# A change to a kernel

A Trainium2 kernel in Tile. Each change is traced through the code before it is run; then its result is given, and at the end why.

## The inputs

From the reference program:

~~~python
D_MODEL = 1024
BATCH = 1
SEQ = 1024
DEPTH = 2
GRID_W = 64
CTX_LEN = 256
HEAD_DIM = 64
D_MIX = D_MODEL
N_GROUPS = 4
GROUP_W = D_MIX // N_GROUPS
N_HEADS_G = GROUP_W // HEAD_DIM
CHUNK = 128
ROPE_PAIRS = HEAD_DIM // 4
ROPE_BASE = 10000.0
RWKV_W_LORA = 32
RWKV_A_LORA = 32
RWKV_G_LORA = 64
RWKV_SHIFT_W = 3 * GROUP_W + RWKV_W_LORA + RWKV_A_LORA + RWKV_G_LORA
RWKV_SPLIT = (GROUP_W, 2 * GROUP_W, 3 * GROUP_W, 3 * GROUP_W + RWKV_W_LORA, 3 * GROUP_W + RWKV_W_LORA + RWKV_A_LORA)
HYENA_EMB = 33
HYENA_BANDS = (HYENA_EMB - 1) // 2
HYENA_FFN = 64
HYENA_ORDER = 2
HYENA_FAST_DECAY = 0.3
HYENA_SLOW_DECAY = 1.5
HYENA_TARGET = 1e-2
D_FF = 2816
DEEPNORM_ALPHA = (2 * DEPTH) ** 0.25
DEEPNORM_BETA = (8 * DEPTH) ** -0.25
LN_EPS = 1e-5
GN_EPS = 1e-5
D_PROJ = sum(SPLIT_SIZES)
F32 = jnp.float32
kernel_name = 'hybrid_mlstm_hyena_retnet_rwkv7_prefix_dit'
~~~

## The kernel

This version passes the check below. Parts that the changes do not touch are left out, as marked.

~~~python
from contextlib import ExitStack
import math
import numpy as np
import concourse.bass as bass
import concourse.tile as tile
from concourse import mybir
from concourse._compat import with_exitstack
F32=mybir.dt.float32
F32R=mybir.dt.float32r
BF16=mybir.dt.bfloat16
ACTF=mybir.ActivationFunctionType
ALU=mybir.AluOpType
# ... lines 13 to 32 left out
def mr_consts():
# ... lines 34 to 36 left out
    mk=np.zeros((128,2,128),np.float32)
# ... lines 38 to 45 left out
    for ft in range(2):
# ... lines 47 to 54 left out
    D=np.zeros((128,4,128))
# ... lines 56 to 74 left out
def dft_consts(L):
# ... lines 76 to 79 left out
    F=np.zeros((128,3*nr,128)); I=np.zeros((128,3*nr,128))
# ... lines 81 to 120 left out
    def tt(s,out,a,b,op): s.e.tensor_tensor(out=out,in0=a,in1=b,op=op)
    def axpy(s,out,a,sc,b,op=ALU.add,tmp=None):
# ... lines 123 to 126 left out
def stage_a(K,E,x,H,CW,ptag):
# ... lines 128 to 144 left out
    T=p.tile([128,2,3,CW],F32,tag="hT",name="T"); U=p.tile([128,2,3,CW],F32,tag="hU",name="U")
# ... lines 146 to 155 left out
def fwd_slot(K,cs,dst_re,dst_im,slot,H,pre,pim,qre=None,qim=None):
    mm=K.nc.tensor.matmul; F,F0=cs
# ... lines 158 to 165 left out
def fft_conv(K,Ksp,x,out,H,CW):
    nc=K.nc; p=K.p_hy; tt=nc.vector.tensor_tensor; A=ALU
    E=Eng(nc,False)
    cs=dft_load(K,H*128,p,"F")
# ... lines 170 to 178 left out
        tt(out=Y[:,0,s0:s0+2],in0=t[:,0,:,0],in1=t[:,1,:,1],op=A.subtract)
        tt(out=Y[:,1,s0:s0+2],in0=t[:,0,:,1],in1=t[:,1,:,0],op=A.add)
# ... lines 181 to 183 left out
    mm=nc.tensor.matmul
# ... lines 185 to 201 left out
        tt(out=o[:,0],in0=BB[:,0],in1=BB[:,2],op=A.add); tt(out=o[:,0],in0=o[:,0],in1=BB[:,1],op=A.add)
        tt(out=o[:,1],in0=BB[:,0],in1=BB[:,2],op=A.subtract); tt(out=o[:,1],in0=o[:,1],in1=BB[:,3],op=A.subtract)
# ... lines 204 to 206 left out
    tt(out=g[:,0,:,0],in0=Br,in1=Rr,op=A.add); tt(out=g[:,1,:,0],in0=Bi,in1=Ri,op=A.subtract)
    tt(out=Hh[:,0],in0=Br,in1=Rr,op=A.subtract); tt(out=Hh[:,1],in0=Bi,in1=Ri,op=A.add)
# ... lines 209 to 214 left out
    tt(out=a[:,0,0],in0=BB[:,0],in1=BB[:,8],op=A.add); tt(out=a[:,0,1],in0=BB[:,0],in1=BB[:,8],op=A.subtract)
    tt(out=pq[:,0,0],in0=a[:,0,0],in1=BB[:,4],op=A.add); tt(out=pq[:,1,0],in0=a[:,0,0],in1=BB[:,4],op=A.subtract)
    tt(out=pq[:,0,1],in0=a[:,0,1],in1=BB[:,12],op=A.subtract); tt(out=pq[:,1,1],in0=a[:,0,1],in1=BB[:,12],op=A.add)
# ... lines 218 to 220 left out
    tt(out=uw[:,0],in0=g1r,in1=g3r,op=A.add); tt(out=uw[:,1],in0=g1r,in1=g3r,op=A.subtract)
    tt(out=uw[:,2],in0=g1i,in1=g3i,op=A.add); tt(out=uw[:,3],in0=g1i,in1=g3i,op=A.subtract)
    tt(out=o[:,0],in0=pq[:,0],in1=g2r,op=A.add); tt(out=o[:,2],in0=pq[:,0],in1=g2r,op=A.subtract)
    tt(out=o[:,1],in0=pq[:,1],in1=g2i,op=A.subtract); tt(out=o[:,3],in0=pq[:,1],in1=g2i,op=A.add)
    tt(out=o[:,0],in0=o[:,0],in1=uw[:,0],op=A.add); tt(out=o[:,2],in0=o[:,2],in1=uw[:,3],op=A.subtract)
    tt(out=a[:,0],in0=uw[:,1],in1=uw[:,2],op=A.subtract); tt(out=a[:,1],in0=uw[:,1],in1=uw[:,2],op=A.add)
    E.axpy(o[:,1],a[:,0],C8,o[:,1]); E.axpy(o[:,3],a[:,1],-C8,o[:,3])
    out(None,o.rearrange("p j q c -> p (j q) c"))
def hyena_filter(K,l,L,Ksp):
    nc=K.nc; p=K.p_hy; H=L//128; pf=K.p_hf
    FT,WIN=K.a['c_FT%d'%L],K.a['c_WIN%d'%L]
    cs=dft_load(K,L,pf,"F")
    TWO=6.28125; REM=float(2*math.pi-6.28125); MAG=float(1.5*2**23)
    CW=128
# ... lines 235 to 239 left out
    ft=p.tile([33,L],F32,tag="hAr",name="fft"); nc.sync.dma_start(ft,FT)
    h=pf.tile([64,L],F32,tag="fh",name="fh"); t1=p.tile([64,L],F32,tag="hE",name="ft1"); t2=p.tile([64,L],F32,tag="h2E",name="ft2")
    for st,(w,src) in enumerate(((w1,ft),(w2,h))):
# ... lines 243 to 254 left out
        for c0 in range(0,256,CW):
# ... lines 256 to 286 left out
        z_tokens(K,zc,NT,dram=K.D['hyx'][:,j*128:j*128+128],pad=False)
def hyena(K,l,pv,last):
# ... lines 289 to 292 left out
    for hf in range(2):
        c0=hf*128
# ... lines 295 to 310 left out
def seg_conv(k,dst,src,w,ctx=True):
# ... lines 312 to 318 left out
def rwkv_params(k,l,pv,p):
    nc=k.nc; tt=nc.vector.tensor_tensor
    c0=p.tile([128,7],F32,name="c0")
    tt(out=c0,in0=pv['mu0'],in1=pv['mu1'],op=ALU.add)
# ... lines 323 to 330 left out
def rwkv_front(k,l,pv,pvr,last):
    nc=k.nc; act=nc.scalar.activation; tt=nc.vector.tensor_tensor; mm=nc.tensor.matmul; D=k.D
    c0,G2=pvr; NL=1024 if last else 1280
    T5=lambda tag: k.p_tmp.tile([128,1280],F32,tag=tag,name=tag,bufs=2 if tag=="tmpA" else 1)
    for j in (6,2,3,4,5,0,1):
# ... lines 336 to 366 left out
        else:
# ... lines 368 to 372 left out
            for o,n in BLOCKS:
                if o>=NL: continue
                b=k.dbank(); mm(b[:,:n],k.bones,t[:,o:o+n],start=True,stop=True)
                tt(out=bv[:,o:o+n],in0=b[:,:n],in1=bv[:,o:o+n],op=ALU.mult)
            nc.vector.tensor_scalar(out=bv[:,:NL],in0=bv[:,:NL],scalar1=pv['nb'][:,6+ft:7+ft],scalar2=None,op0=ALU.add)
            store_fm(k,D['bv'][ft*128:ft*128+128],bv,False,NL)
def rwkv(K,l,pv,last,p1,p2):
    nc=K.nc; tt=nc.vector.tensor_tensor
    YF=p1.tile([128,10,4,64],F32,name="YF")
    W2=p1.tile([128,2,512],F32,name="W2"); nc.gpsimd.memset(W2,0.0)
    for i,(w,o) in enumerate((('rwkv_w2','rwkv_w0'),('rwkv_a2','rwkv_a0'))):
        nc.sync.dma_start(W2[i*64:i*64+32,i].rearrange("p (d c) -> p d c",d=2),K.a[w][l].rearrange("d p c -> p d c"))
        nc.sync.dma_start(W2[i*64+32:i*64+33,i],K.a[o][l:l+1].rearrange("o d c -> o (d c)"))
    TWA=p1.tile([128,1280],F32,name="TWA"); nc.sync.dma_start(TWA,K.D['twa'])
    rmask=p1.tile([128,2,128],F32,name="rmask"); nc.sync.dma_start(rmask,K.a['c_rwmask'])
    xl0=p1.tile([128,32,8],F32,name="xl0"); nc.sync.dma_start(xl0,K.a['c_xl0'])
    smask=p1.tile([128,8*65],F32,name="smask"); nc.gpsimd.memset(smask,1.0); nc.gpsimd.memset(smask.rearrange("p (a b) -> p a b",b=65)[:,:,0:1],0.0)
    kas=p1.tile([128,2,2,2],F32,name="kas")
    for a in range(2):
        r=slice(64,128) if a==0 else slice(0,64); o=slice(0,64) if a==0 else slice(64,128)
# ... lines 393 to 399 stand in the diff
    C=dict(AR=AR,XT=XT,YF=YF,W2=W2,TWA=TWA,rmask=rmask,xl0=xl0,smask=smask,kas=kas,p=p2,l=l,pv=pv,last=last,seen=set())
    NS=10
    st=[rwkv_prep(K,C,0)]
# ... lines 403 to 408 stand in the diff
            a,b={1:(8,9),6:(3,4),7:(2,5),8:(1,6),9:(0,7)}[s]
            sl=slice(a,b+1,b-a)
            group_norm(K,YF[:,sl],K.D['yw'].rearrange("(t p) c -> p t c",p=128)[:,sl],2,p2.tile([128,8,64],F32,tag="gq",name="gq"))
        if s+1<NS: rwkv_tail(K,C,st[s+1])
        if s+2<NS: st.append(rwkv_prep(K,C,s+2))
def rwkv_prep(K,C,s):
    nc=K.nc; act=nc.scalar.activation; tt=nc.vector.tensor_tensor; mm=nc.tensor.matmul; ts=nc.vector.tensor_scalar
    p=C['p']; pv=C['pv']; offs=(FWT[s]*128,BWT[s]*128); bank=K.dbank; A=ALU
# ... lines 417 to 419 left out
    for d in range(2):
        for q in range(2):
            r=slice(64,128) if q==0 else slice(0,64)
# ... lines 423 to 426 left out
    bb=[bank(),bank()]
    for d in range(2):
        for ft in range(2):
            o=slice(d*256+ft*128,d*256+ft*128+128)
            for i in range(2): mm(bb[i][:,o],C['W2'][:,i,o],C['TWA'][:,offs[d]:offs[d]+128],start=True,stop=True)
    act(out=lw[:,:,1:65],in_=bb[0].rearrange("p (a t) -> p a t",t=64),func=ACTF.Tanh,scale=0.5)
    act(out=As.rearrange("p d f t -> p (d f t)"),in_=bb[1],func=ACTF.Tanh,scale=0.5)
    ex=p.tile([128,8,65],F32,tag="cs",name="ex")[:,:,1:65]
    act(out=ex,in_=bb[0].rearrange("p (a t) -> p a t",t=64),func=ACTF.Exp)
# ... lines 436 to 438 left out
    cs=p.tile([128,8,65],F32,tag="cs",name="cs")
    nc.vector.tensor_tensor_scan(out=cs.rearrange("p a t -> p (a t)"),data0=C['smask'],data1=lw.rearrange("p a t -> p (a t)"),initial=0.0,op0=A.mult,op1=A.add)
    tt(out=lw,in0=cs,in1=cs[:,:,32:33].to_broadcast([128,8,65]),op=A.subtract)
# ... lines 442 to 446 left out
    for i,(a,b) in enumerate((((En,0),(Ep,64)),((Ep,64),(En,0)))):
        for d,(T,c) in enumerate((a,b)): act(out=io[:,i,d],in_=T[:,d,:,:,c],func=ACTF.Copy)
    v4=lambda t: t.rearrange("p f (c t) -> p f c t",t=64)
    ar=C['AR'][s%len(C['AR'])]; bk=p.tile([128,2,2,2,2,64],F32,tag="BK",name="bk")
# ... lines 451 to 457 stand in the diff
        if d==0: Wp,W,Wi=E[:,:,:,0:64],E[:,:,:,1:65],N[:,:,:,1:65]
        else: Wp,W,Wi=N[:,:,:,1:65],N[:,:,:,0:64],E[:,:,:,0:64]
        for q in range(2):
            r=slice(q*64,q*64+64)
# ... lines 462 to 464 left out
        for c in range(2):
            b=bank()
            for f in range(2): mm(b[:,f*256:f*256+256],bk[:,d,f,c].rearrange("p a t -> p (a t)"),ar[:,d,f,c].rearrange("p q a t -> p (q a t)"),start=True,stop=True)
            tt(out=G[:,d,c].rearrange("p f q t -> p (f q) t"),in0=b.rearrange("p (a t) -> p a t",a=4),in1=C['rmask'][:,d].unsqueeze(1).to_broadcast([128,4,128]),op=A.mult)
        for q in range(2):
            for blk in range(2):
                r=slice(q*64+blk*32,q*64+blk*32+32)
                src=G[r,d,:,:,q,blk*32:blk*32+32].rearrange("p c f t -> p (c f) t")
                if d==0: nc.vector.transpose(out=NB[r,0],in_=src)
                else: act(out=NB[r,1],in_=src,func=ACTF.Copy)
        b=bank()
# ... lines 476 to 493 left out
def rwkv_tail(K,C,P):
# ... lines 495 to 505 left out
    for u in range(4):
        c,f=u//2,u%2; o=slice(u*32,u*32+32)
        for q in range(2):
            lo=slice(q*64,q*64+32); hi=slice(q*64+32,q*64+64)
# ... lines 510 to 513 left out
    for u in range(4):
        o=slice(u*32,u*32+32)
        for q in range(2):
            lo=slice(q*64,q*64+32); hi=slice(q*64+32,q*64+64)
# ... lines 518 to 520 left out
    for q in range(2):
        lo=slice(q*64,q*64+32); hi=slice(q*64+32,q*64+64)
        act(out=XT[lo,0,:,hi],in_=bv[lo],func=ACTF.Copy)
        nc.vector.tensor_copy(out=XT[hi,1,:,lo],in_=bv[hi])
def rwkv_chain(K,C,P,Pn,s):
# ... lines 526 to 534 left out
    for i in range(2):
        for d in range(2):
# ... lines 537 to 543 left out
            U=p.tile([128,2,64],F32,tag="U%d"%d,name="U")
# ... lines 545 to 562 left out
    if need_y:
        for d in range(2):
            t=tiles[d]; Yv=YF[:,t].rearrange("p (f q) e -> p f q e",q=2)
            for q in range(2):
                bb=yb[q][:,d*128:d*128+128].rearrange("p (f e) -> p f e",f=2)
# ... lines 568 to 572 left out
def group_norm(K,Y,out_y,nt,sqt):
    nc=K.nc
    v=Y[:,0:nt]; h=Y.shape[2]; n=nt*h; th=lambda t: t[:,:n].rearrange("p (t h) -> p t h",h=h)
# ... lines 576 to 579 left out
    nc.vector.tensor_tensor(out=v,in0=v,in1=s.unsqueeze(3).to_broadcast([128,nt,h,64]),op=ALU.subtract)
# ... lines 581 to 584 left out
    nc.vector.tensor_tensor(out=q,in0=v,in1=r.unsqueeze(3).to_broadcast([128,nt,h,64]),op=ALU.mult)
    nc.sync.dma_start(out_y,q.rearrange("p t h d -> p t (h d)"))
def mlstm(K,l,GA,last,side=None):
    nc=K.nc; p=K.p_ml; tt=nc.vector.tensor_tensor; act=nc.scalar.activation; mm=nc.tensor.matmul
    A=ALU
    D=K.D
    C={n:p.tile(list(K.a['c_'+n].shape),F32,tag="mRU0" if n=="mdec" else "c"+n,name="c"+n) for n in ('J','msel','mdec','mbd')}
    for n in C: nc.sync.dma_start(C[n],K.a['c_'+n])
    identb=p.tile([128,128],BF16,name="identb"); nc.vector.tensor_copy(out=identb,in_=K.ident)
    mk=p.tile([128,2,128],F32,tag="mRU1",name="mk"); nc.sync.dma_start(mk,K.a['c_mmask'])
# ... lines 595 to 604 stand in the diff
    GT=p.tile([128,10,2,40],F32,tag="mCS",name="mGT")
    nc.gpsimd.memset(GT,0.0)
    s1=p.tile([128,10,2,4],F32,tag="mM",name="ms1"); s2=p.tile([128,10,2,4],F32,tag="mL",name="ms2"); s3=p.tile([128,10,2,4],F32,tag="mI",name="ms3")
    for d in range(2):
# ... lines 609 to 613 left out
        nc.vector.scalar_tensor_tensor(out=b_,in0=b_,scalar=1.0,in1=a_,op0=A.subtract,op1=A.subtract)
        tt(out=c_,in0=c_,in1=b_,op=A.subtract)
        o=32+4*d
        nc.vector.scalar_tensor_tensor(out=GT[:,:,d,o:o+4],in0=f,scalar=0.0,in1=c_,op0=A.min,op1=A.subtract)
        nc.vector.tensor_copy(out=GT[:,:,d,4*d:4*d+4],in_=gv[:,:,d,0])
    IG=p.tile([8,1280],F32,tag="mI",name="mIG"); LF=p.tile([8,1280],F32,tag="mL",name="mLF")
    for i0 in range(0,10,4):
        n=min(4,10-i0); b=K.mbank()
        for q in range(n):
            mm(b[0:40,q*128:q*128+128],GT[:,FWT[i0+q],0],K.ident,start=True,stop=False)
# ... lines 624 to 631 left out
    W=p.tile([72,1280],F32,tag="mA",name="mW"); nc.gpsimd.memset(W,0.0)
    tt(out=U,in0=B,in1=M[:,1:1281],op=A.subtract)
    tt(out=VO[0:8],in0=IG,in1=B,op=A.subtract)
    c3=lambda t: t.rearrange("p (c t) -> p c t",t=128)
    mprev=M[:,0:1280:128].unsqueeze(2); mnew=M[:,128:1281:128].unsqueeze(2); bl=c3(B)[:,:,127:128]
    tt(out=c3(W[0:8]),in0=c3(U),in1=mprev.to_broadcast([8,10,128]),op=A.add)
    e=p.tile([8,10,2],F32,name="me")
    tt(out=e[:,:,0:1],in0=bl,in1=mnew,op=A.subtract)
    tt(out=e[:,:,1:2],in0=e[:,:,0:1],in1=mprev,op=A.add)
    tt(out=c3(IG),in0=c3(VO[0:8]),in1=e[:,:,0:1].to_broadcast([8,10,128]),op=A.add)
# ... lines 642 to 645 left out
    b=K.mbank()
    for ft in range(2):
        for d in range(2): mm(b[:,(ft*2+d)*10:(ft*2+d)*10+10],C['mdec'][0:8,(ft*2+d)*128:(ft*2+d)*128+128],e[:,:,1],start=True,stop=True)
    act(out=DEC.rearrange("p a b c -> p (a b c)"),in_=b[:,0:40],func=ACTF.Copy)
    TM=p.tile([128,10,2,12],F32,name="mTM")
    b=K.mbank()
# ... lines 652 to 659 left out
    act(out=TM.rearrange("p a b c -> p (a b c)"),in_=b[:,0:240],func=ACTF.Copy)
    CS=p.tile([128,10,2,2,65],F32,tag="mCS",name="mCS")
    nc.gpsimd.memset(CS[:,FWT[0],:,0],0.0); nc.gpsimd.memset(CS[:,BWT[0],:,1],0.0)
    for i in range(9):
# ... lines 664 to 671 stand in the diff
            for h in range(4):
                p0=(h%2)*64
                mm(bv[p0:p0+64,h//2],kb[:,h],V[:,t,h],start=True,stop=True)
            for ft in range(2): nc.vector.scalar_tensor_tensor(out=CS[:,nx,ft,d],in0=CS[:,t,ft,d],scalar=DEC[:,ft,d,i:i+1],in1=bv[:,ft],op0=A.mult,op1=A.add)
# ... lines 676 to 683 left out
    nt=8 if last else 10
    for n,t in enumerate(range(nt)):
        iF,iB=FWT.index(t),BWT.index(t)
        if side: side(9+n)
        qt=qz[n%2]
        for h in range(2): nc.sync.dma_start(qt[h*64:h*64+64,:,h],K.D['mqk'][0:256,t*128:t*128+128].rearrange("(f h p) t -> h p f t",h=2,p=64)[h])
        SD=[];
        for d in range(2):
# ... lines 692 to 694 left out
            vo=VO[:,iF*128:iF*128+128] if d==0 else VOr[:,(9-iB)*128:(9-iB)*128+128]
            b=K.mbank()
            mm(b,vo,ru,start=True,stop=False)
            mm(b.rearrange("p (h i) -> p h i",h=4),identb,mmaskb[:,d].to_broadcast([128,4,128]),start=False,stop=True)
# ... lines 699 to 706 stand in the diff
        it=[K.mbank(),K.mbank()]
        for f in range(2):
            for h in range(2): mm(it[f][:,h*130:h*130+130],qt[:,f,h],CS[:,t,f].rearrange("p d c -> p (d c)"),start=True,stop=True)
        wi=TM[:,t,:,0:4].rearrange("p d (f q) -> p d f q",q=2)
        for f in range(2):
            tt(out=nv[:,:,f],in0=it[f][:,0:260].rearrange("p (h d c) -> p d h c",h=2,d=2),in1=wi[:,:,f].unsqueeze(3).to_broadcast([128,2,2,65]),op=A.mult)
        for d in range(2):
            b=K.mbank()
# ... lines 715 to 719 left out
        tt(out=dn,in0=dn,in1=TM[:,t,:,8:12].unsqueeze(3),op=A.max)
        nc.vector.reciprocal(out=dn,in_=dn)
        tt(out=NUM[:,:,:,0:64],in0=NUM[:,:,:,0:64],in1=dn.to_broadcast([128,2,4,64]),op=A.mult)
        tt(out=Y[:,t],in0=NUM[:,0,:,0:64],in1=NUM[:,1,:,0:64],op=A.add)
        if t%2: group_norm(K,Y[:,t-1:t+1],tm(K.D['ym'],10)[:,t-1:t+1],2,p.tile([128,8,64],F32,tag="mA",name="gq"))
def retention(K,l,last):
    nc=K.nc; p=K.p_rt; tt=nc.vector.tensor_tensor; act=nc.scalar.activation; mm=nc.tensor.matmul
    A=ALU; D=K.D
    C={n:p.tile(list(K.a['c_'+n].shape),F32,name="c"+n) for n in ('rD','rQD','rKD','rCD','rcos','rsin')}
# ... lines 729 to 745 left out
        tt(out=k2,in0=hv(KK_[:,t]).unsqueeze(2).to_broadcast([128,4,2,64]),in1=C['rKD'].unsqueeze(3).to_broadcast([128,4,2,64]),op=A.mult)
# ... lines 747 to 750 left out
        for q,T in ((slice(0,64),FWT),(slice(64,128),BWT)):
# ... lines 752 to 754 left out
    nt=8 if last else 10
    for t in range(nt):
# ... lines 757 to 759 left out
        T=p.tile([128,4,128],F32,tag="rT",name="rT",bufs=2)
        act(out=T.rearrange("p a b -> p (a b)"),in_=b,func=ACTF.Copy)
        q2=p.tile([128,4,2,64],F32,tag="rq2",name="q2",bufs=2)
        tt(out=q2,in0=hv(Q[:,t]).unsqueeze(2).to_broadcast([128,4,2,64]),in1=C['rQD'].unsqueeze(3).to_broadcast([128,4,2,64]),op=A.mult)
# ... lines 764 to 767 left out
        gr=[K.bank(),K.bank()]
        for h in range(4):
            p0=(h%2)*64; f=h//2
# ... lines 771 to 782 left out
def setup(k):
    nc,tc=k.nc,k.tc
    pc=k.p_c
    k.ident=pc.tile([128,128],F32,name="ident"); nc.sync.dma_start(k.ident,k.a['c_ident'])
    k.eps5=pc.tile([128,1],F32,name="eps5"); nc.gpsimd.memset(k.eps5,1e-5)
    k.eps12=pc.tile([128,1],F32,name="eps12"); nc.gpsimd.memset(k.eps12,1e-12)
def load_rows(k,specs,name,pool):
    nc=k.nc
    n=sum(s[2] for s in specs)
    st=k.p_st.tile([128,128],F32,tag="rowst",name="rowst")
# ... lines 793 to 811 left out
def params_ffn(k,l,pool):
    a=k.a
    return load_rows(k,[('cw',rows(a['ffn_conv_w'][l]),66),('cb',a['ffn_conv_b'][l:l+1].rearrange("o (j p) -> (o j) p",p=128),22)],"pvf%d"%l,pool)
def mod_cols(k,l,m0,pool,name,both):
    d=k.modrow[l]
    specs=[]
    for s in range(2 if both else 1):
        specs.append((s,d[s:s+1,m0*1024:(m0+2)*1024].rearrange("o (j p) -> (o j) p",p=128),16))
    o=load_rows(k,specs,name,pool)
    for s in o: k.nc.vector.tensor_scalar(out=o[s][:,8:16],in0=o[s][:,8:16],scalar1=1.0,scalar2=None,op0=ALU.add)
    return o
def ada_setup(k):
    nc=k.nc
    st=k.p_st.tile([128,128],F32,tag="rowst",name="rowst")
    nc.sync.dma_start(st[0:8],rows(k.a['c'])); nc.sync.dma_start(st[8:16],k.a['c_ctx'].rearrange("(j p) -> j p",p=128))
    b=k.bank(); nc.tensor.transpose(b[:,0:16],st[0:16],k.ident[0:16,0:16])
    k.sc=k.p_c.tile([128,8,2],F32,name="sc")
    nc.scalar.activation(out=k.sc.rearrange("p k s -> p s k"),in_=b[:,0:16].rearrange("p (s k) -> p s k",s=2),func=ACTF.Silu)
    k.modrow=[k.p_dram.tile([2,6144],F32,name="modrow%d"%l) for l in range(2)]
def ada(k,l,g,pool,bank=None,bufs=2,n=1):
    nc=k.nc; W=1024//n; w4=W//4
    for p in range(n):
        c0=g*1024+p*W
        ab=pool.tile([128,w4],F32,tag="adab",name="ab",bufs=1)
        for i in range(4): nc.sync.dma_start(ab[32*i:32*i+2],k.a['ada_b'][l:l+1,c0+i*w4:c0+i*w4+w4].to_broadcast([2,w4]))
        b=(bank or k.dbank)()
        for q in range(8):
            w=pool.tile([128,W],F32,tag="adaw",name="adaw",bufs=bufs)
            nc.sync.dma_start(w,k.a['ada_w'][l,q*128:q*128+128,c0:c0+W])
            for i in range(4): nc.tensor.matmul(b[32*i:32*i+2,0:w4],k.sc[:,q],w[:,i*w4:i*w4+w4],start=(q==0),stop=(q==7))
        for i in range(4):
# ... lines 843 to 857 stand in the diff
            ab=pool.tile([128,64],F32,tag="adab",name="ab",bufs=2)
# ... lines 859 to 865 stand in the diff
                nc.sync.dma_start(k.modrow[l][:,c0+j*64:c0+j*64+64],ab[r])
            if u+1<len(units): load(u+1)
    return step
def ln_stats(k,x):
    nc=k.nc; p=k.p_sm
    st=p.tile([128,2,6],F32,tag="bst",name="bst",bufs=3); mv=p.tile([128,4],F32,tag="bmv",name="bmv",bufs=6)
    for h in range(2): nc.vector.bn_stats(out=st[:,h],in_=x[:,h*512:h*512+512])
    nc.vector.bn_aggr(out=mv[:,0:2],in_=st)
# ... lines 874 to 880 left out
def to_u(k,t,x,mc,pool):
    nc=k.nc; c=slice(t*128,t*128+128)
    tm=pool.tile([128,8,128],F32,tag="tum",name="tum",bufs=1)
    for h in range(2):
        b=k.dbank()
        for q in range(4): nc.tensor.transpose(b[:,q*128:q*128+128],x[:,(h*4+q)*128:(h*4+q)*128+128],k.ident)
        for q in range(4):
            f=h*4+q
            if q<2: nc.vector.tensor_scalar(out=tm[:,f],in0=b[:,q*128:q*128+128],scalar1=mc[:,8+f:9+f],scalar2=mc[:,f:f+1],op0=ALU.mult,op1=ALU.add)
# ... lines 890 to 915 stand in the diff
    nc=k.nc
    w=load_w(k,k.a['w_in'][l,:,c0:c0+128].rearrange("(q p) c -> p q c",p=128),k.p_w,"w",[128,8,128],stbufs=1)
    z=k.p_z.tile([128,1283],F32,tag="z",name="z",bufs=2)
    for q in (0,1025,1282): nc.gpsimd.memset(z[:,q:q+1],0.0)
    for o,n in BLOCKS:
        if o==1024 and not ctx: continue
        b=k.dbank()
        mm3(k,b[:,:n],[((w[0][:,q],w[1][:,q]),(k.uh[:,q,o:o+n],k.ul[:,q,o:o+n])) for q in range(8)])
        oo=o+1 if o<1024 else o+2
        nc.scalar.activation(out=z[:,oo:oo+n],in_=b[:,:n],func=ACTF.Copy)
    return z
def gates(k,l,pool,pga):
    nc=k.nc
    st=pool.tile([128,8,16],F32,name="gst"); nc.sync.dma_start(st,k.a['w_in'][l,:,1024:1040].rearrange("(q p) c -> p q c",p=128))
    w1=pool.tile([128,8,32],F32R,name="gw1"); w2=pool.tile([128,8,16],F32R,name="gw2")
    nc.vector.tensor_copy(out=w1[:,:,0:16],in_=st)
    nc.vector.tensor_tensor(out=w1[:,:,16:32],in0=st,in1=w1[:,:,0:16],op=ALU.subtract)
    nc.vector.tensor_copy(out=w2,in_=st)
# ... lines 934 to 944 left out
def z_tokens(k,z,nt,dst=None,dram=None,pad=True):
    nc=k.nc
    off=lambda t:(t*128+1 if t<8 else t*128+2) if pad else t*128
    for t0 in range(0,nt,4):
        n=min(4,nt-t0); b=k.dbank()
        for q in range(n): nc.tensor.transpose(b[:,q*128:q*128+128],z[:,off(t0+q):off(t0+q)+128],k.ident)
        bv=b[:,0:n*128].rearrange("p (t c) -> p t c",c=128)
        if dram is None: nc.scalar.activation(out=dst(t0,n),in_=bv,func=ACTF.Copy)
        else:
            s=k.p_tmp.tile([128,4,128],F32,tag="ztok",name="ztok",bufs=2)
            nc.scalar.activation(out=s[:,:n],in_=bv,func=ACTF.Copy)
            for i,dr in enumerate(dram if isinstance(dram,list) else [dram]):
                w=dr.shape[1]; nc.sync.dma_start(dr[t0*128:(t0+n)*128].rearrange("(t p) c -> p t c",p=128),s[:,:n,i*w:i*w+w])
# ... lines 958 to 960 left out
        nc.sync.dma_start(dram[:,0:1024],t[:,1:1025])
        if n>1024: nc.sync.dma_start(dram[:,1024:1280],t[:,1026:1282])
    else: nc.sync.dma_start(dram[:,0:n],t[:,0:n])
def mix_out(k,l,pv,last,wo):
# ... lines 965 to 971 stand in the diff
            c=slice(g0*128,g0*128+256)
            y=po.tile([128,2,1024],F32,tag="yt",name="yt",bufs=1)
            for i,n in enumerate(('ym','yh','yr','yw')):
                nc.sync.dma_start(y[:,:,i*256:i*256+256],D[n][g0*128:g0*128+256].rearrange("(t p) c -> p t c",p=128))
            g=po.tile([128,4,2,256],F32,tag="gt",name="gt",bufs=1)
            for i,n in enumerate(('go','gr','gw','bv')):
                nc.sync.dma_start(g[:,i],D[n][:,c].rearrange("(f p) t -> p f t",p=128))
            for f2 in range(4):
                if f2%2==0: yT=po.tile([128,4,256],F32,tag="yT",name="yT",bufs=1)
                b=k.bank()
                for q in range(2):
                    for t in range(2): nc.tensor.transpose(b[:,q*256+t*128:q*256+t*128+128],y[:,t,(f2*2+q)*128:(f2*2+q)*128+128],k.ident)
                for q in range(2):
                    f=f2*2+q; ps=b[:,q*256:q*256+256]; ng,nb=pv['ng'][:,f:f+1],pv['nb'][:,f:f+1]
                    if f2<3: nc.scalar.activation(out=yT[:,f%4],in_=ps,func=ACTF.Identity,scale=ng,bias=nb)
                    else: nc.vector.scalar_tensor_tensor(out=yT[:,f%4],in0=ps,scalar=ng,in1=g[:,3,q],op0=ALU.mult,op1=ALU.add)
# ... lines 988 to 995 left out
        def out(t):
# ... lines 997 to 1000 left out
            xt=po.tile([128,1024],F32,tag="xt",name="xt",bufs=2); nc.sync.dma_start(xt,D['x'][c])
# ... lines 1002 to 1008 left out
def row_tiles(k,l,m,names,pool,both):
    nc=k.nc; o={}
    o['m']=[]
    for s in range(2 if both else 1):
        t=pool.tile([128,1024],F32,name="rm%d"%s); nc.sync.dma_start(t,k.modrow[l][s:s+1,m*1024+0:m*1024+1024].to_broadcast([128,1024])); o['m'].append(t)
    for q,n in zip('gb',names):
        t=pool.tile([128,1024],F32,name="r"+q); nc.sync.dma_start(t,k.a[n][l:l+1].to_broadcast([128,1024])); o[q]=t
    return o
def residual_tail(k,t,xt,m,bc,xdst,mc,pool,final=None):
    nc=k.nc; c=slice(t*128,t*128+128)
    nc.vector.scalar_tensor_tensor(out=xt,in0=xt,scalar=ALPHA,in1=m,op0=ALU.mult,op1=ALU.add)
    ln_apply(k,xt,xt)
    nc.gpsimd.tensor_tensor(out=xt,in0=xt,in1=bc['g'],op=ALU.mult)
    nc.gpsimd.tensor_tensor(out=xt,in0=xt,in1=bc['b'],op=ALU.add)
    if final is not None:
        nc.sync.dma_start(final[c],xt); return
    nc.sync.dma_start(xdst[c],xt)
    ln_apply(k,m,xt)
    to_u(k,t,m,mc,pool)
def ffn(k,l,last,out):
    nc=k.nc; a=k.a; tt=nc.vector.tensor_tensor
# ... lines 1030 to 1090 stand in the diff
    for n in ('ym','yh','yr','yw'): d[n]=dt(n,[1280,256])
    for n in ('go','gr','gw','bv'): d[n]=dt(n,[256,1280])
    d['x']=dt('x',[1280,1024]); d['x1']=dt('x1',[1280,1024])
    d['rqkv']=dt('rqkv',[1280,768]); d['hyx']=dt('hyx',[1280,768]); d['mqk']=dt('mqk',[512,1280]); d['mv']=dt('mv',[1280,256])
    w=d['wrk']=dt('wrk',[1024,1280]); d['wr']=w[0:256]; d['wv']=dt('wv',[1280,256]); d['wvf']=dt('wvf',[256,1280]); d['twa']=dt('twa',[128,1280])
# ... lines 1096 to 1098 left out
def open_u(k):
    k.ucm=k.tc.tile_pool(name="u",bufs=1,side="right"); pu=k.ucm.__enter__()
    k.uh=pu.tile([128,8,1280],F32R,name="uh"); k.ul=pu.tile([128,8,1280],F32R,name="ul")
def close_u(k):
    k.ucm.__exit__(None,None,None)
def ret_proj(k,l,pv,last):
    nc=k.nc; D=k.D; nfull=1024 if last else 1280
    for j in range(8):
        z=proj(k,l,1808+j*128,(not last) or 2<=j<6)
        if j<6: z_tokens(k,z,8 if (last and j<2) else 10,dram=D['rqkv'][:,j*128:j*128+128])
        else:
            nc.scalar.activation(out=z[:,1:1025 if last else 1282],in_=z[:,1:1025 if last else 1282],func=ACTF.Silu)
# ... lines 1111 to 1127 left out
def filters(k,l):
    with k.tc.tile_pool(name="hf",bufs=1,side="right") as k.p_hf, k.tc.tile_pool(name="hfy",bufs=1,side="right") as k.p_hy:
# ... lines 1130 to 1136 left out
def layer(k,l,out):
    nc=k.nc; last=l==1
    D=k.D=k.Ds[l]; k.Dn=k.Ds[l+1] if not last else None
    with ExitStack() as es:
        P=lambda **kw: es.enter_context(k.tc.tile_pool(**kw))
        pl=P(name="pl",bufs=1)
        pv=params_mix(k,l,pl)
        with ExitStack() as ed:
            P2=lambda **kw: ed.enter_context(k.tc.tile_pool(**kw))
            k.p_w=P2(name="w",bufs=1); k.p_z=P2(name="z",bufs=1); k.p_tmp=P2(name="tmp",bufs=1)
            pg=P2(name="pg",bufs=1)
            pvr=rwkv_params(k,l,pv,pg)
            k.bones=pg.tile([128,128],F32,name="bones"); nc.sync.dma_start(k.bones,k.a['c_bones'])
            k.sum16=pg.tile([32,16],F32,name="sum16"); nc.sync.dma_start(k.sum16,k.a['c_sum16'])
            GA=gates(k,l,pg,pl)
            hyena_proj(k,l,pv,last)
            if l>0: filters(k,l)
            ret_proj(k,l,pv,last)
            with k.tc.tile_pool(name="hy",bufs=1,side="right") as k.p_hy:
                hyena(k,l,pv,last)
            rwkv_front(k,l,pv,pvr,last)
            with k.tc.tile_pool(name="rt",bufs=1,side="right") as k.p_rt:
                retention(k,l,last)
            mlstm_proj(k,l,pv,last)
        close_u(k)
        psum(k,cbank=2,ybank=2,dbank=2,mbank=2)
# ... lines 1163 to 1175 stand in the diff
    ffn(k,l,last,out)
@with_exitstack
def tile_backbone(ctx,tc,aps,out):
    k=K(); k.nc=nc=tc.nc; k.tc=tc; k.a=aps
    P=lambda **kw: ctx.enter_context(tc.tile_pool(**kw))
    k.p_dram=P(name="dr",bufs=1,space=bass.MemoryType.DRAM)
    k.p_c=P(name="c",bufs=1); k.p_sm=P(name="sm",bufs=2); k.p_st=P(name="st",bufs=1)
    k.psum_es=None; psum(k,bank=5,dbank=3)
# ... lines 1184 to 1187 left out
    with tc.tile_pool(name="pre",bufs=1) as pre:
        for g in range(2): ada(k,0,g,pre,bufs=6)
        mc=mod_cols(k,0,0,pre,"mcs",True)
        for t in range(10):
            xt=pre.tile([128,1024],F32,tag="x",name="xt",bufs=3); c=slice(t*128,t*128+128)
            nc.sync.dma_start(xt,aps['x'][0,c] if t<8 else aps['ctx'][0,(t-8)*128:(t-8)*128+128])
            nc.sync.dma_start(k.Ds[0]['x'][c],xt)
# ... lines 1195 to 1214 left out
~~~

## The check

Each version is built for the chip and then run in the instruction-level simulator with its race detector on. The run must end, and the outputs must be finite and agree with the reference within bounds. A version can fail by a data race, a semaphore race, a deadlock, NaN or inf, wrong values, a read of memory that it has not written, or a refusal by the build. The simulator fills memory that was never written with NaN and refuses most reads of bytes that still belong to an earlier tile. Tile gives a tile its slot at its first write; tiles of one tag take their slots in the order in which the code first writes them, while other ready work may be reordered; a deadlock over slots is found when the kernel is built.

## Change 1, to the kernel above

~~~diff
--- before.py
+++ after.py
@@ -393,7 +393,7 @@
         nc.gpsimd.memset(kas[o,a],0.5)
         nc.vector.tensor_scalar(out=kas[r,a,0],in0=pv['ka'][r],scalar1=0.5,scalar2=None,op0=ALU.mult)
         nc.vector.tensor_scalar(out=kas[r,a,1],in0=pv['ka'][r],scalar1=-0.5,scalar2=1.0,op0=ALU.mult,op1=ALU.add)
-    AR=[p1.tile([128,2,2,2,2,2,64],F32,name="AR%d"%i) for i in range(3 if l else 2)]
+    AR=[p1.tile([128,2,2,2,2,2,64],F32,name="AR%d"%i) for i in range(3)]
     for t in AR: nc.gpsimd.memset(t[64:128,:,:,:,0],0.0); nc.gpsimd.memset(t[0:64,:,:,:,1],0.0)
     XT=[p1.tile([128,2,4,128],F32,name="XT%d"%i) for i in range(2)]
     for t in XT: nc.gpsimd.memset(t,0.0)
@@ -403,6 +403,7 @@
     rwkv_inverse(K,C,st[0]); rwkv_tail(K,C,st[0])
     st.append(rwkv_prep(K,C,1))
     for s in range(NS):
+        yield
         if s+1<NS: rwkv_inverse(K,C,st[s+1])
         rwkv_chain(K,C,st[s],st[s+1] if s+1<NS else None,s)
         if s==1 and not last or s>5:
@@ -451,7 +452,7 @@
     for a in range(2):
         for ft in range(2): act(out=bk[:,:,ft,:,a],in_=As[:,:,ft].rearrange("p d (c t) -> p d c t",t=64),func=ACTF.Identity,scale=C['kas'][:,a,0,ft:ft+1],bias=C['kas'][:,a,1,ft:ft+1])
         for d in range(2): tt(out=bk[:,d,:,:,a],in0=bk[:,d,:,:,a],in1=v4(rkk[:,d,4-2*a:6-2*a]),op=A.mult)
-    G=p.tile([128,2,2,2,2,128],F32,tag="G",name="G",bufs=2); bt=p.tile([128,2,2,2,2,64],F32,tag="BKT",name="bt",bufs=3 if C["l"] else 2)
+    G=p.tile([128,2,2,2,2,128],F32,tag="G",name="G",bufs=2); bt=p.tile([128,2,2,2,2,64],F32,tag="BKT",name="bt",bufs=3)
     NB=p.tile([128,2,4,32],F32,tag="NB",name="NB")
     for d in range(2):
         E,N=Ep[:,d],En[:,d]
@@ -595,10 +596,12 @@
     mmaskb=p.tile([128,2,1,128],BF16,name="mmaskb")
     nc.gpsimd.tensor_copy(out=mmaskb[:,:,0],in_=mk)
     cmask8=p.tile([8,1280],F32,tag="mA",name="cmask8"); nc.gpsimd.memset(cmask8,1.0); nc.gpsimd.memset(cmask8[:,0:1280:128],0.0)
-    kT=p.tile([128,2,1280],F32,name="mk")
+    def keys(t):
+        kT=p.tile([128,2,128],F32,tag="mk",name="mk",bufs=4)
+        nc.sync.dma_start(kT,K.D['mqk'][256:512,t*128:t*128+128].rearrange("(f p) t -> p f t",p=128))
+        return kT
     V=p.tile([128,10,4,65],F32,name="mV"); nc.gpsimd.memset(V[:,:,:,64:65],1.0)
     for t in range(10): nc.sync.dma_start(V[:,t,:,0:64],D['mv'][t*128:t*128+128].rearrange("p (h d) -> p h d",h=4))
-    for f in range(2): nc.sync.dma_start(kT[:,f],D['mqk'][256+f*128:384+f*128])
     gb=p.tile([128,16],F32,name="mgb"); nc.sync.dma_start(gb,K.a['mlstm_gate_b'][l:l+1].rearrange("o a h -> o (a h)").to_broadcast([128,16]))
     gv=GA.rearrange("p t (d q h) -> p t d q h",d=2,q=2)
     tt(out=GA,in0=GA,in1=gb.unsqueeze(1).to_broadcast([128,10,16]),op=A.add)
@@ -664,8 +667,8 @@
         if side: side(i)
         for d,T in ((0,FWT),(1,BWT)):
             t,nx=T[i],T[i+1]
-            b=K.mbank()
-            for ft in range(2): nc.tensor.transpose(b[:,ft*128:ft*128+128],kT[:,ft,t*128:t*128+128],K.ident)
+            b=K.mbank(); kT=keys(t)
+            for ft in range(2): nc.tensor.transpose(b[:,ft*128:ft*128+128],kT[:,ft],K.ident)
             kb=p.tile([128,4,64],F32,tag="mI" if d==0 else "mL",name="kb")
             tt(out=kb,in0=b[:,0:256].rearrange("p (h d) -> p h d",h=4),in1=TM[:,t,d,4:8].unsqueeze(2).to_broadcast([128,4,64]),op=A.mult)
             b=K.mbank(); bv=b[:,0:130].rearrange("p (f c) -> p f c",f=2)
@@ -699,8 +702,8 @@
             D=p.tile([128,4,128],F32,tag="mI" if d==0 else "mL",name="D")
             act(out=D.rearrange("p h i -> p (h i)"),in_=b,func=ACTF.Exp)
             SD.append(D)
-        gr=K.mbank()
-        for f in range(2): mm(gr[:,f*256:f*256+256],kT[:,f,t*128:t*128+128],qt[:,f].rearrange("p h t -> p (h t)"),start=True,stop=True)
+        gr=K.mbank(); kT=keys(t)
+        for f in range(2): mm(gr[:,f*256:f*256+256],kT[:,f],qt[:,f].rearrange("p h t -> p (h t)"),start=True,stop=True)
         for D in SD: tt(out=D,in0=gr.rearrange("p (h i) -> p h i",h=4),in1=D,op=A.mult)
         NUM=p.tile([128,2,4,65],F32,tag="mM",name="NUM")
         nv=NUM.rearrange("p d (f q) c -> p d f q c",q=2)
@@ -843,15 +846,15 @@
             r=slice(32*i,32*i+2)
             nc.vector.tensor_tensor(out=ab[r],in0=ab[r],in1=b[r,0:w4],op=ALU.add)
             nc.sync.dma_start(k.modrow[l][:,c0+i*w4:c0+i*w4+w4],ab[r])
-def ada_steps(k,todo,pool,bank):
+def ada_steps(k,todo,pool,bank,ns):
     nc=k.nc; units=[(l,g*1024+p*256) for l,g in todo for p in range(4)]; w={}
     def load(u):
         l,c0=units[u]; w[u]=[]
-        for h in range(2):
-            t=pool.tile([128,4,256],F32,tag="adaw",name="adaw",bufs=2); w[u].append(t)
-            nc.sync.dma_start(t,k.a['ada_w'][l,h*512:h*512+512,c0:c0+256].rearrange("(q p) c -> p q c",p=128))
+        for h in range(4):
+            t=pool.tile([128,2,256],F32,tag="adaw",name="adaw",bufs=2); w[u].append(t)
+            nc.sync.dma_start(t,k.a['ada_w'][l,h*256:h*256+256,c0:c0+256].rearrange("(q p) c -> p q c",p=128))
     def step(i):
-        a,b=(i*len(units)+18)//19,((i+1)*len(units)+18)//19
+        a,b=((j*len(units)+ns-1)//ns for j in (i,i+1))
         for u in range(a,b):
             if u==0: load(0)
             l,c0=units[u]
@@ -859,7 +862,7 @@
             for j in range(4): nc.sync.dma_start(ab[32*j:32*j+2],k.a['ada_b'][l:l+1,c0+j*64:c0+j*64+64].to_broadcast([2,64]))
             ps=bank()
             for q in range(8):
-                for j in range(4): nc.tensor.matmul(ps[32*j:32*j+2,0:64],k.sc[:,q],w[u][q//4][:,q%4,j*64:j*64+64],start=(q==0),stop=(q==7))
+                for j in range(4): nc.tensor.matmul(ps[32*j:32*j+2,0:64],k.sc[:,q],w[u][q//2][:,q%2,j*64:j*64+64],start=(q==0),stop=(q==7))
             for j in range(4):
                 r=slice(32*j,32*j+2)
                 nc.vector.tensor_tensor(out=ab[r],in0=ab[r],in1=ps[r,0:64],op=ALU.add)
@@ -890,26 +893,27 @@
             else: nc.scalar.activation(out=tm[:,f],in_=b[:,q*128:q*128+128],func=ACTF.Identity,scale=mc[:,8+f:9+f],bias=mc[:,f:f+1])
     nc.scalar.activation(out=k.uh[:,:,c],in_=tm,func=ACTF.Copy)
     nc.gpsimd.tensor_tensor(out=k.ul[:,:,c],in0=tm,in1=k.uh[:,:,c],op=ALU.subtract)
-def split(k,h,lo,st,pool_lo=False):
+def split(k,h,lo,st):
     k.nc.scalar.activation(out=h,in_=st,func=ACTF.Copy)
-    (k.nc.gpsimd if pool_lo else k.nc.vector).tensor_tensor(out=lo,in0=st,in1=h,op=ALU.subtract)
+    k.nc.vector.tensor_tensor(out=lo,in0=st,in1=h,op=ALU.subtract)
 def mm3(k,ps,pairs):
     n=len(pairs); mm=k.nc.tensor.matmul
     for i,((lh,ll),(rh,rl)) in enumerate(pairs):
         mm(ps,lh,rh,start=(i==0),stop=False)
         mm(ps,lh,rl,start=False,stop=False)
         mm(ps,ll,rh,start=False,stop=(i==n-1))
-def load_w(k,src,pool,tag,shape,stbufs=2,bufs=2,pool_lo=False):
-    st=pool.tile(shape,F32,tag="wst",name="wst",bufs=stbufs); k.nc.sync.dma_start(st,src)
+def load_w(k,src,stpool,tag,shape,stbufs=2,bufs=2,pool=None):
+    pool=pool or stpool
+    st=stpool.tile(shape,F32,tag="wst",name="wst",bufs=stbufs); k.nc.sync.dma_start(st,src)
     h=pool.tile(shape,F32R,tag=tag+"h",name=tag+"h",bufs=bufs); lo=pool.tile(shape,F32R,tag=tag+"l",name=tag+"l",bufs=bufs)
-    split(k,h,lo,st,pool_lo)
+    split(k,h,lo,st)
     return h,lo
 def load_wo(k,l,pool):
     wo=[[pool.tile([128,1024],F32R,name="wo%d%d"%(q,i)) for i in range(2)] for q in range(8)]
     for q in range(8):
         for c in range(4):
             cs=slice(c*256,c*256+256)
-            st=pool.tile([128,256],F32,tag="wst",name="wst",bufs=4); k.nc.sync.dma_start(st,k.a['w_out'][l,q*128:q*128+128,cs])
+            st=pool.tile([128,256],F32,tag="wst",name="wst",bufs=3); k.nc.sync.dma_start(st,k.a["w_out"][l,q*128:q*128+128,cs])
             split(k,wo[q][0][:,cs],wo[q][1][:,cs],st)
     return wo
 def proj(k,l,c0,ctx):
@@ -965,7 +969,7 @@
     nc=k.nc; D=k.D; tt=nc.vector.tensor_tensor
     nt=8 if last else 10
     with ExitStack() as es:
-        po=es.enter_context(k.tc.tile_pool(name="po",bufs=1))
+        po=es.enter_context(k.tc.tile_pool(name="po",bufs=1,side="right"))
         mc=mod_cols(k,l,3,po,"mc3",not last)
         bc=row_tiles(k,l,2,('ln1_g','ln1_b'),po,not last)
         def prep(g0):
@@ -1030,61 +1034,61 @@
     T=1024 if last else 1280; nt=T//128
     blocks=BLOCKS[:2] if last else BLOCKS
     with ExitStack() as es:
-        pf=es.enter_context(k.tc.tile_pool(name="pf",bufs=1))
+        pf=es.enter_context(k.tc.tile_pool(name="pf",bufs=1,side="right"))
         facc=pf.tile([128,nt,1024],F32,name="facc")
-        with ExitStack() as e2:
-            pw=e2.enter_context(k.tc.tile_pool(name="fw",bufs=1))
-            pv=params_ffn(k,l,pw)
-            NF=22; PART=2
-            for p0 in range(0,NF,PART):
-                gs=[];wd=[]
-                for f in range(p0,p0+PART):
-                    wa=load_w(k,a['ffn_w_up'][l,:,f*128:f*128+128].rearrange("(q p) c -> p q c",p=128),pw,"w",[128,8,128])
-                    wb=load_w(k,a['ffn_w_up'][l,:,2816+f*128:2816+f*128+128].rearrange("(q p) c -> p q c",p=128),pw,"w",[128,8,128])
-                    z=pw.tile([128,1283],F32,tag="fz",name="fz",bufs=1)
-                    for q in (0,1025,1282): nc.gpsimd.memset(z[:,q:q+1],0.0)
-                    for o,n in blocks:
-                        b=k.dbank()
-                        mm3(k,b[:,:n],[((wa[0][:,q],wa[1][:,q]),(k.uh[:,q,o:o+n],k.ul[:,q,o:o+n])) for q in range(8)])
-                        oo=o+1 if o<1024 else o+2
-                        nc.scalar.activation(out=z[:,oo:oo+n],in_=b[:,:n],func=ACTF.Copy)
-                    bb=[]
-                    for o,n in blocks:
-                        b=k.bank(); bb.append(b)
-                        mm3(k,b[:,:n],[((wb[0][:,q],wb[1][:,q]),(k.uh[:,q,o:o+n],k.ul[:,q,o:o+n])) for q in range(8)])
-                    n=1281 if not last else 1024
-                    c=pw.tile([128,1281],F32,tag="fc",name="fc",bufs=2)
-                    cw=lambda i: pv['cw'][:,i*22+f:i*22+f+1]
-                    nc.vector.tensor_scalar(out=c[:,:n],in0=z[:,1:1+n],scalar1=cw(1),scalar2=pv['cb'][:,f:f+1],op0=ALU.mult,op1=ALU.add)
-                    nc.vector.scalar_tensor_tensor(out=c[:,:n],in0=z[:,0:n],scalar=cw(0),in1=c[:,:n],op0=ALU.mult,op1=ALU.add)
-                    nc.vector.scalar_tensor_tensor(out=c[:,:n],in0=z[:,2:2+n],scalar=cw(2),in1=c[:,:n],op0=ALU.mult,op1=ALU.add)
-                    nc.scalar.activation(out=c[:,:n],in_=c[:,:n],func=ACTF.Silu)
-                    gh=pw.tile([128,T],F32R,tag="gh",name="gh",bufs=3); gl=pw.tile([128,T],F32R,tag="gl",name="gl",bufs=3)
-                    for b,(o,m) in zip(bb,blocks):
-                        oo=o if o<1024 else o+1
-                        tt(out=c[:,oo:oo+m],in0=c[:,oo:oo+m],in1=b[:,:m],op=ALU.mult)
-                        nc.scalar.activation(out=gh[:,o:o+m],in_=c[:,oo:oo+m],func=ACTF.Copy)
-                        tt(out=gl[:,o:o+m],in0=c[:,oo:oo+m],in1=gh[:,o:o+m],op=ALU.subtract)
-                    gs.append((gh,gl))
-                    wd.append(load_w(k,a['ffn_w_down'][l,f*128:f*128+128,:],pw,"wd",[128,1024]))
-                for t in range(nt):
-                    for i in range(2):
-                        b=k.bank()
-                        mm3(k,b,[((g[0][:,t*128:t*128+128],g[1][:,t*128:t*128+128]),(w[0][:,i*512:i*512+512],w[1][:,i*512:i*512+512])) for g,w in zip(gs,wd)])
-                        d=facc[:,t,i*512:i*512+512]
-                        if p0==0: nc.vector.tensor_copy(out=d,in_=b)
-                        else: tt(out=d,in0=d,in1=b,op=ALU.add)
-        po=es.enter_context(k.tc.tile_pool(name="fo",bufs=1))
-        bc=row_tiles(k,l,5,('ln2_g','ln2_b'),po,not last)
-        mc=None if last else mod_cols(k,l+1,0,po,"mc0",True)
-        if not last:
-            for g in range(2,6): ada(k,l+1,g,po,bank=k.bank,bufs=4)
-        for t in range(nt):
-            c=slice(t*128,t*128+128); s=0 if t<8 else 1
-            xt=po.tile([128,1024],F32,tag="xt",name="xt",bufs=2); nc.sync.dma_start(xt,k.D['x1'][c])
-            m=facc[:,t]
-            tt(out=m,in0=m,in1=bc['m'][s],op=ALU.mult)
-            residual_tail(k,t,xt,m,bc,k.Dn['x'] if not last else None,None if last else mc[s],po,final=out if last else None)
+        pg=es.enter_context(k.tc.tile_pool(name="fg",bufs=1,side="right"))
+        ew=ExitStack(); pw=ew.enter_context(k.tc.tile_pool(name="fw",bufs=1))
+        pv=params_ffn(k,l,pw)
+        NF=22; PART=2
+        for p0 in range(0,NF,PART):
+            gs=[];wd=[]
+            for f in range(p0,p0+PART):
+                wa=load_w(k,a['ffn_w_up'][l,:,f*128:f*128+128].rearrange("(q p) c -> p q c",p=128),pw,"w",[128,8,128])
+                wb=load_w(k,a['ffn_w_up'][l,:,2816+f*128:2816+f*128+128].rearrange("(q p) c -> p q c",p=128),pw,"w",[128,8,128])
+                z=pw.tile([128,1283],F32,tag="fz",name="fz",bufs=1)
+                for q in (0,1025,1282): nc.gpsimd.memset(z[:,q:q+1],0.0)
+                for o,n in blocks:
+                    b=k.dbank()
+                    mm3(k,b[:,:n],[((wa[0][:,q],wa[1][:,q]),(k.uh[:,q,o:o+n],k.ul[:,q,o:o+n])) for q in range(8)])
+                    oo=o+1 if o<1024 else o+2
+                    nc.scalar.activation(out=z[:,oo:oo+n],in_=b[:,:n],func=ACTF.Copy)
+                bb=[]
+                for o,n in blocks:
+                    b=k.bank(); bb.append(b)
+                    mm3(k,b[:,:n],[((wb[0][:,q],wb[1][:,q]),(k.uh[:,q,o:o+n],k.ul[:,q,o:o+n])) for q in range(8)])
+                n=1281 if not last else 1024
+                c=pw.tile([128,1281],F32,tag="fc",name="fc",bufs=2)
+                cw=lambda i: pv['cw'][:,i*22+f:i*22+f+1]
+                nc.vector.tensor_scalar(out=c[:,:n],in0=z[:,1:1+n],scalar1=cw(1),scalar2=pv['cb'][:,f:f+1],op0=ALU.mult,op1=ALU.add)
+                nc.vector.scalar_tensor_tensor(out=c[:,:n],in0=z[:,0:n],scalar=cw(0),in1=c[:,:n],op0=ALU.mult,op1=ALU.add)
+                nc.vector.scalar_tensor_tensor(out=c[:,:n],in0=z[:,2:2+n],scalar=cw(2),in1=c[:,:n],op0=ALU.mult,op1=ALU.add)
+                nc.scalar.activation(out=c[:,:n],in_=c[:,:n],func=ACTF.Silu)
+                gh=pg.tile([128,T],F32R,tag="gh",name="gh",bufs=3); gl=pg.tile([128,T],F32R,tag="gl",name="gl",bufs=3)
+                for b,(o,m) in zip(bb,blocks):
+                    oo=o if o<1024 else o+1
+                    tt(out=c[:,oo:oo+m],in0=c[:,oo:oo+m],in1=b[:,:m],op=ALU.mult)
+                    nc.scalar.activation(out=gh[:,o:o+m],in_=c[:,oo:oo+m],func=ACTF.Copy)
+                    tt(out=gl[:,o:o+m],in0=c[:,oo:oo+m],in1=gh[:,o:o+m],op=ALU.subtract)
+                gs.append((gh,gl))
+                wd.append(load_w(k,a['ffn_w_down'][l,f*128:f*128+128,:],pw,"wd",[128,1024],pool=pg))
+            end=p0+PART>=NF
+            if end:
+                ew.close(); po=es.enter_context(k.tc.tile_pool(name="fo",bufs=1))
+                bc=row_tiles(k,l,5,('ln2_g','ln2_b'),po,not last)
+                mc=None if last else mod_cols(k,l+1,0,po,"mc0",True)
+            for t in range(nt):
+                if end:
+                    xt=po.tile([128,1024],F32,tag="xt",name="xt",bufs=2); nc.sync.dma_start(xt,k.D['x1'][t*128:t*128+128])
+                for i in range(2):
+                    b=k.bank()
+                    mm3(k,b,[((g[0][:,t*128:t*128+128],g[1][:,t*128:t*128+128]),(w[0][:,i*512:i*512+512],w[1][:,i*512:i*512+512])) for g,w in zip(gs,wd)])
+                    d=facc[:,t,i*512:i*512+512]
+                    if p0==0: nc.vector.tensor_copy(out=d,in_=b)
+                    else: tt(out=d,in0=d,in1=b,op=ALU.add)
+                if end:
+                    s=0 if t<8 else 1; m=facc[:,t]
+                    nc.gpsimd.tensor_tensor(out=m,in0=m,in1=bc['m'][s],op=ALU.mult)
+                    residual_tail(k,t,xt,m,bc,k.Dn['x'] if not last else None,None if last else mc[s],po,final=out if last else None)
 def scratch(k,l):
     d={}
     dt=lambda n,s: k.p_dram.tile(s,F32,name="%s_%d"%(n,l))
@@ -1163,13 +1167,15 @@
         with ExitStack() as ew:
             with ExitStack() as er:
                 R=lambda **kw: er.enter_context(k.tc.tile_pool(bufs=1,side="right",**kw))
-                p1=R(name="r1"); p2=R(name="r2"); pa=R(name="pa") if l==0 else None
+                p1=R(name="r1"); p2=R(name="r2"); pa=R(name="pa")
                 with k.tc.tile_pool(name="ml",bufs=1) as k.p_ml:
-                    rwkv(k,l,pv,last,p1,p2)
-                    side=ada_steps(k,((0,2),(0,3),(0,4),(0,5),(1,0),(1,1)),pa,k.mbank) if l==0 else None
+                    scan=rwkv(k,l,pv,last,p1,p2)
+                    for _ in range(7): next(scan)
+                    side=ada_steps(k,[(l,g) for g in range(2,6)]+[(1,g) for g in range(2) if l==0],pa,k.mbank,17 if last else 19)
                     mlstm(k,l,GA,last,side)
                 pw=ew.enter_context(k.tc.tile_pool(name="pw",bufs=1))
                 wo=load_wo(k,l,pw)
+                for _ in scan: pass
             psum(k,bank=5,dbank=3)
             open_u(k)
             mix_out(k,l,pv,last,wo)
~~~

### Trace

1. Hunks in order.
 - `AR` becomes three 8 KiB tiles in `p1` in both layers.
 - `yield` turns `rwkv` into a generator.
 - `bt` (tag `BKT`) gets three slots in both layers.
 - `kT` (10 KiB whole) becomes `keys(t)`, tag `mk`, four 1 KiB slots; its two readers index `kT[:,f]`.
 - `ada_steps` takes `ns`; `adaw` becomes four `[128,2,256]` tiles per unit over two slots.
 - `split`/`load_w` lose `pool_lo`; `load_w` gains `pool`; `wst` in `load_wo` drops to 3.
 - `po` in `mix_out`, and `pf`/`pg` in `ffn`, go to the right side; the last down-projection pass is fused with the residual tail.
 - `layer` pauses the scan after seven `next` calls, runs `mlstm` and `load_wo`, then drains it.

2. Generator. Does the pause lose or repeat a trip? The first `next` runs the setup and stops at the yield of s=0; the seventh stops at the yield of s=6, with trips 0 to 5 done. `for _ in scan: pass` runs 6, 7, 8, 9. The writers of `yw` for s>5 are traced after `load_wo` but before `psum(k,bank=5,dbank=3)` and `mix_out`. `p1`, `p2` and the old PSUM pools are still open there, since `er` encloses the drain and `psum(k,bank=5,dbank=3)` comes after it. The printed body uses `C['p']`, `p1` and `K.dbank`, not `p_ml`. The chain's bodies are partly left out and are not guessed at.

3. Rotation. Does a third `AR` in layer 0 leave unzeroed halves? `for t in AR: nc.gpsimd.memset(...)` covers all three, and prep picks `s%len(C['AR'])`: s=0→0, s=2→2, s=3→0, s=9→0. Layer 1 ran with that count already.

4. `keys`. Who writes the bytes? `K.D['mqk'][256:512,...]` rearranged as `(f p) t` puts row 256+f*128+p in `kT[p,f]`, as the two removed DMAs did. `D` is rebound to a tile by `D=p.tile(...)` later in the loop, but the helper names `K.D`. For t=0 the columns are 0:128, for t=9 1152:1280, within 1280. Each tile has one writing DMA and readers right behind it: two transposes, or two matmuls for `gr`. The fifth tile waits for the first one's transposes, which depend on nothing later. Operand shapes are [128,128] as before.

5. `adaw`. Four tiles, two slots: is there a cycle? `load(0)` writes h=0,1 into slots 0,1. The first write of h=2 must wait for h=0's release. That release comes from matmuls q=0,1, since `w[u][q//2]` is tile 0 for them; they need tile 0, `k.sc` and a bank, not tile 2. Other ready work may pass the waiting DMA, so `ab` loads and q=0,1 proceed; h=2 lands, q=4,5 read it; h=3 follows q=2,3. Then `load(u+1)`'s first tile waits on q=4,5 of u, already traced. The chain points only backwards, so it closes.
 Addresses: tile h holds rows h*256+(q%2)*128, which is q*128 for q=2h or 2h+1.

6. Accumulation in `ps`. The four j groups share a bank but start at partitions 0, 32, 64, 96. By the Trainium skill's PSUM page, a starting matmul clears the bits of its bank in the quadrants it writes only, so the interleaved groups do not clear each other. Smaller weight tiles do not alter that.

7. Step counts. Layer 0: 24 units, 19 steps, `side(i)` for 0..8 and `side(9+n)` for n 0..9. Layer 1: `nt=8`, so indices 0..16, 17 steps; 16 units. Step 0: a=16//17=0, b=32//17=1. Step 8: a=144//17=8, b=160//17=9. Step 16: a=272//17=16 and b=288//17=16, empty, with unit 15 done at step 15 (256//17=15 to 16). All units run and `u==0` is hit.

8. Modulation rows. The loop `ada(k,l+1,g,...)` for g 2..5 is gone from `ffn`. Who writes `modrow[1]` columns 2048:6144? Layer 1's `side`, through `[(l,g) for g in range(2,6)]`. Readers are `row_tiles(k,l,2`, `mod_cols(k,l,3` and `row_tiles(k,l,5`, all in layer 1's `mix_out` and `ffn`, traced later. `mod_cols(k,l+1,0` in layer 0 reads groups 0 and 1, still produced in layer 0. `modrow` is a DRAM tile, so the read-after-write is tracked.

9. Pool stacks. Right: `er`'s pools close, then `u`, then `po`, which closes inside `mix_out`; then `pf`, `pg` on top of `u`. On `es` exit `fo` leaves the left, `pg` and `pf` the right. Layer 0's `u` stays until `close_u` in the next layer. Left: `ml` closes before `pw` opens; `fw` closes through `ew.close()` before `fo` opens. Each side is last in, first out.

10. Space. During `mlstm`, compared with the passing layer 1: minus 6 KiB for keys, plus 4 KiB `adaw` and 0.5 KiB `adab`, so 1.5 KiB less. Layer 0 now has the same tile counts as layer 1, so it rests on that configuration too. At `load_wo`, layer 1 grows 4.5−1=3.5 KiB and layer 0 by 8+4−4−1=7; `pw` is 64+3 KiB in the place `ml` left, and `ml`'s total cannot be formed because lines are left out. Its visible `V`, `CS` and several 5 KiB rows are of similar order, so this remains an unverified sum. In `ffn` the same tiles are only split between pools; the tail holds `u` 80, `facc` 40, `pg` 30+16, `fo` near 28 KiB, lower than before the close.

11. `ffn` tail. Does any line read a closed pool? After `ew.close()` the last pass reads `gs` and `wd`, both in `pg` (`gh`, `gl`, and `wdh`/`wdl` via `pool=pg`); `pv` and `wst` are not read again. Is `k.uh` overwritten early? `to_u` writes columns t*128, and the up-projections that read it are all traced before; the down matmuls do not read it. `nc.gpsimd.tensor_tensor(out=m,in0=m,in1=bc['m'][s]` has SBUF operands only, legal for an engine without PSUM access, and its add into `facc` on VectorE precedes it as a tracked dependency. p0=20 is the last trip, and 20+2>=22 makes `end` true once.

12. Signatures. Printed callers pass `stbufs`, `bufs` or `pool=pg`, none `pool_lo`. `pool or stpool` keeps the others in one pool.

13. Forecast: the riskiest access is the third `adaw` tile written ahead of the matmuls that free its slot; the index `w[u][q//2]` closes it, since those matmuls need only the first tile. The remaining doubt is the unseen space total around `pw`. The version should pass.

Verdict before the run: it passes the check (chance of passing: 85 in 100).

### Result

The version passed the check.

## Why change 1 passed

A near version produced NaN or inf:

~~~text
NonfiniteError: modrow1_86 has 32768 nan elements, 25%
~~~

From that version to this one (the hunks that bear on the fault; one other is left out):

~~~diff
--- before.py
+++ after.py
@@ -847,5 +847,5 @@
             nc.vector.tensor_tensor(out=ab[r],in0=ab[r],in1=b[r,0:w4],op=ALU.add)
             nc.sync.dma_start(k.modrow[l][:,c0+i*w4:c0+i*w4+w4],ab[r])
-def ada_steps(k,todo,pool,bank):
+def ada_steps(k,todo,pool,bank,ns):
     nc=k.nc; units=[(l,g*1024+p*256) for l,g in todo for p in range(4)]; w={}
     def load(u):
@@ -855,5 +855,5 @@
             nc.sync.dma_start(t,k.a['ada_w'][l,h*256:h*256+256,c0:c0+256].rearrange("(q p) c -> p q c",p=128))
     def step(i):
-        a,b=(i*len(units)+18)//19,((i+1)*len(units)+18)//19
+        a,b=((j*len(units)+ns-1)//ns for j in (i,i+1))
         for u in range(a,b):
             if u==0: load(0)
@@ -1170,5 +1172,5 @@
                     scan=rwkv(k,l,pv,last,p1,p2)
                     for _ in range(7): next(scan)
-                    side=ada_steps(k,[(l,g) for g in range(2,6)]+[(1,g) for g in range(2) if l==0],pa,k.mbank)
+                    side=ada_steps(k,[(l,g) for g in range(2,6)]+[(1,g) for g in range(2) if l==0],pa,k.mbank,17 if last else 19)
                     mlstm(k,l,GA,last,side)
                 pw=ew.enter_context(k.tc.tile_pool(name="pw",bufs=1))
~~~

The place that could most easily break is the move of `modrow[1]` groups 2 to 5 from the `ada(k,l+1,g,...)` loop in `ffn` into layer 1's `side`. In layer 1 `last` holds, so `nt=8`, and `side` is called with 0 to 8 and 9 to 16: 17 calls for 16 units. The code's rule: every unit must fall inside the calls made.

The new formula with `17 if last else 19` gives step 15 the range 256//17=15 to 272//17=16, so unit 15 runs. Layer 0 has ten tiles, hence 19 calls for 24 units.

The near version kept `(i*len(units)+18)//19`. Its last call, i=16, ends at (17*16+18)//19=290//19=15, so units 0 to 14 run and unit 15 is never issued. Unit 15 is `(1,5)` with p=3, columns 5888:6144 of `modrow[1]`.

`row_tiles(k,l,5,...)` reads 5120:6144 broadcast to 128 partitions: 131072 elements, of which 128*256=32768 are unwritten. That is the message's 32768 and 25%, under the name `modrow1_86`. The count, with the step ranges, pins the columns; that this read is the one caught is likely, since the message names no instruction. The hunk that fuses the tail in `ffn` is not needed to explain it.

On a chip. No chip run of this version is shown, and a pass in the simulator leaves that open.

The trace in hindsight. The forecast was right. Step 7 decided it: its step ranges recount correctly, including unit 15 at step 15, and step 8 names the readers that need those columns. Step 12 is false in "Printed callers pass `stbufs`, `bufs` or `pool=pg`": no printed `load_w` call passes `bufs`; `proj` passes `stbufs=1`, the down-projection `pool=pg`, the two up-projections neither. Its conclusion about `pool_lo` stands for the printed callers. Step 5 is false in "The chain points only backwards": within a unit, tiles h=2 and h=3 are written in the code before the matmuls that free their slots. The chain closes because those matmuls need only tiles 0 and 1, and other ready work may pass the waiting DMAs.

Step 13 names the `adaw` slot as riskiest; the near run shows the step count was the fragile place. Step 10's sum around `pw` rested on left-out lines, and its "similar order" was a guess; the pass settles that the build found room. Step 2 left the chain's hidden bodies open; the pass settles those for the simulator only.

To carry over. When work is spread over callbacks with a fixed divisor and moved to a layer that makes fewer calls, compute the last call's upper bound and compare it with the unit count, then find the reader of the last unit's columns.
